# A change to a kernel

A Trainium2 kernel in raw Bass. Each change is traced through the code before it is run; then its result is given, and at the end why.

## The inputs

From the reference program:

~~~python
D_MODEL = 1024
BATCH = 1
SEQ = 1024
DEPTH = 1
CHUNK = 64
HEAD_DIM = 64
PLE_DIM = 256
EPS = 1e-6
A_HEADS = 8
A_KV_HEADS = 2
A_GROUP = A_HEADS // A_KV_HEADS
A_WINDOW = 128
A_BAND_CHUNKS = A_WINDOW // CHUNK
A_WIDTH = A_HEADS * HEAD_DIM
A_QKV = (A_HEADS + 2 * A_KV_HEADS) * HEAD_DIM
B_HEADS = 16
B_HEAD_DIM = 64
B_WIDTH = B_HEADS * B_HEAD_DIM
B_GROUPS = 2
B_STATE = 128
B_CONV = 4
B_XBC = B_WIDTH + 2 * B_GROUPS * B_STATE
B_IN = B_WIDTH + B_XBC + B_HEADS
C_HEADS = 8
C_WIDTH = C_HEADS * HEAD_DIM
C_LEFT_CHUNKS = 8
C_BAND_CHUNKS = C_LEFT_CHUNKS + 1
C_REL_FUTURE = CHUNK - 1
C_REL_PAST = 256
C_REL_SIZE = C_REL_FUTURE + C_REL_PAST + 1
C_QKV = 3 * C_WIDTH
MIX_WIDTH = A_WIDTH + B_WIDTH + C_WIDTH
IN_WIDTH = A_QKV + B_IN + C_QKV
PEER_HEADS = 8
PEER_KEYS = 128
PEER_EXPERTS = PEER_KEYS * PEER_KEYS
PEER_KEY_DIM = 256
PEER_TOPK = 16
PEER_TOKEN_BLOCK = 128
kernel_name = "hybrid_stream_swa_ssd_chunkrel_peer"
~~~

The reference program's inputs, by name, type and shape:

~~~text
x: float32 [1, 1024, 1024]
p: float32 [1, 1, 1024, 256]
mix_norm: float32 [1, 1024]
w_in: float32 [1, 1024, 4880]
a_q_norm: float32 [1, 64]
a_k_norm: float32 [1, 64]
a_sinks: float32 [1, 8]
a_out_norm: float32 [1, 512]
b_conv_w: float32 [1, 4, 1536]
b_conv_b: float32 [1, 1536]
b_dt_bias: float32 [1, 16]
b_a_log: float32 [1, 16]
b_d: float32 [1, 16]
b_out_norm: float32 [1, 1024]
c_q_norm: float32 [1, 64]
c_k_norm: float32 [1, 64]
c_rel_bias: float32 [1, 8, 320]
c_out_norm: float32 [1, 512]
w_out: float32 [1, 2048, 1024]
ffn_norm: float32 [1, 1024]
peer_w_query: float32 [1, 1024, 2048]
peer_sub_keys: float32 [1, 8, 2, 128, 128]
peer_u: float32 [1, 16384, 1024]
peer_v: float32 [1, 16384, 1024]
ple_norm: float32 [1, 1024]
ple_w_gate: float32 [1, 1024, 1024]
ple_w_proj: float32 [1, 256, 1024]
~~~

## The kernel

This version passes the check below. Parts that the changes do not touch are left out, as marked.

~~~python
from contextlib import ExitStack
import numpy as np
import concourse.bass as bass
from concourse import mybir
F32 = mybir.dt.float32
U32 = mybir.dt.uint32
ALU = mybir.AluOpType
ACT = mybir.ActivationFunctionType
AX = mybir.AxisListType
P = 128
SEQ, D = 1024, 1024
TILES = SEQ // P
DCH = D // P
CHUNK, HD = 64, 64
# ... lines 15 to 19 left out
B_WIDTH, B_HEADS, B_GROUPS, B_CONV = 1024, 16, 2, 4
# ... lines 21 to 28 left out
PH, PK, PKD, TOPK = 8, 128, 256, 16
KK = PH * TOPK
GT = 2
GROUPS = TILES // GT
NG = GT * P
RW, UNIT, WCH = 4, 512, 4
RU, RV, Q = 6, 8, 4
# ... lines 36 to 38 left out
EDGE = 4
LAG = 12
PART = 2 * TOPK
# ... lines 42 to 49 left out
class Chain:
    def __init__(self, eng, sem):
        self.eng, self.sem, self.n = eng, sem, 0
    def link(self, ins):
        self.n += 1
        ins.then_inc(self.sem, 1)
        self.eng.wait_ge(self.sem, self.n)
def blend(*lists):
    at = [((i + 0.5) / len(steps), n, i) for n, steps in enumerate(lists) for i in range(len(steps))]
    return [lists[n][i] for _, n, i in sorted(at)]
def tiles_of(g):
    return range(g * GT, g * GT + GT)
# ... lines 62 to 67 left out
    for n, (_, t) in enumerate(c_items(g, half)):
# ... lines 69 to 73 left out
def a_steps(g):
    pairs = [(t, p) for t in tiles_of(g) for p in range(A_PAIRS)]
    out = [("a_s", *pairs[0]), ("a_s", *pairs[1]), ("a_t", *pairs[0])]
    for i, (t, p) in enumerate(pairs):
        if i + 2 < len(pairs):
            out.append(("a_s", *pairs[i + 2]))
        out.append(("a_v", t, p))
        if p == A_PAIRS - 1:
            out.append(("a_o", t))
        if i + 1 < len(pairs):
            out.append(("a_t", *pairs[i + 1]))
    return out
def project(g, unit):
    return [("p", g, unit, half) for half in range(2)]
def projected_steps(g):
    turn = lambda kind: [("c_turn", t, kind) for t in tiles_of(g)]
    sub = [("sub", j) for j in range(4)] if g == 0 else []
    return ([("p", g, "akv", 1)] + project(g, "aq") + [("root", g, "a")] + project(g, "ck") + sub + [("a_k", g)]
            + [("a_turn", t) for t in tiles_of(g)] + [("root", g, "ck")] + project(g, "cq") + turn("ck") + [("root", g, "cq")]
            + project(g, "cv") + turn("cq"))
def c_steps(g):
    out = []
    for half in range(2):
        items, units = c_items(g, half), c_units(g, half)
        out += [("c_s", g, half, 0), ("c_s", g, half, 1)]
        ahead = 2
        for u, parts in enumerate(units):
            out.append(("c_u", g, half, u))
            for n, k in parts:
                if k == items[n][1] and ahead < len(items):
                    out.append(("c_s", g, half, ahead))
                    ahead += 1
            if u:
                out.append(("c_v", g, half, u - 1))
        out += [("c_v", g, half, len(units) - 1), ("c_o", g, half)]
    return out
def x_steps(g):
    out = [("dt", g), ("dt_soft", g)]
    for c in range(XCH):
        out.append(("x", g, c))
# ... lines 114 to 125 stand in the diff
    return [(c, first + i) for first in (0, 2) for c in range(2) for i in range(2)]
def o_steps(g):
    return [("o", g, c, part) for c, part in o_order(g)]
def query_steps(g, units):
    out = []
    for u in units:
        out += project(g, f"q{u}")
        out += [(st, t, u) for st in ("q_t", "q_s") for t in tiles_of(g)]
# ... lines 134 to 145 stand in the diff
            n2_t=1.2, q_t=1.2, q_s=1.2)
def slot_steps(n):
    t, h, s = n // KK, n // TOPK % PH, n % TOPK
# ... lines 149 to 192 left out
def beside_slots():
# ... lines 194 to 199 left out
    for g, (begin, end) in zip(range(1, GROUPS), FRONT_SPANS):
        steps = front_steps(g) + query_steps(g, range(QUERY_UNITS))
        cost = np.cumsum([PACE.get(st[0], 0.2) for st in steps])
        n, first, last = begin, slot_time(begin), slot_time(end)
# ... lines 204 to 225 left out
        self.filled, self.copied, self.banks, self.used = {}, {}, {}, {}
        self.last, self.held, self.turn = {}, {}, 0
# ... lines 228 to 235 left out
        self.filled[name] = self.filled.get(name, 0) + counted
        self.copied[name] = begin + copies
# ... lines 238 to 247 left out
def plan_banks():
    plan = BankPlan()
    copies_of = dict(akv=3, aq=2, ck=2, cq=2, cv=1)
    singles = dict(n1_t=1, sub=1, a_k=GT, a_turn=1, c_turn=1, a_t=1, c_u=1, x=3, z=1, dt=1, cs=5, b_turn=2, b_cb=2, b_off=1, b_diag=1,
                   b_state=1, y_t=1, n2_t=1, q_t=1, q_s=1, rows=1, w_turn=1, g_p=1, g_t=1)
# ... lines 253 to 277 left out
        elif kind in ("a_s", "c_s"):
# ... lines 279 to 287 left out
        elif kind in ("g_mm", "g_ple") and at[1] == 0:
            plan.take((kind, at[0]), pool, 2, 1, hold=(kind == "g_ple" and at[0] == LAST))
        elif kind in singles:
# ... lines 291 to 298 left out
class Trunk:
    def __init__(self, nc, ctx, io):
# ... lines 301 to 310 left out
        self.ps = ctx.enter_context(nc.psum_tensor("ps", [P, 8, 512], F32))
# ... lines 312 to 319 left out
        self.eps = sb("eps", [P, 1])
# ... lines 321 to 336 left out
        self.cs = sb("cs", [P, HB])
# ... lines 338 to 341 left out
        self.ms = sb("ms", [P, 10])
# ... lines 343 to 355 left out
        self.seg = cut(8192, 2048).rearrange("p (h l) -> p h l", l=P)
# ... lines 357 to 361 left out
        self.x_in = in_yT(2048, 2048).rearrange("p (b n) -> p b n", n=D)
# ... lines 363 to 365 left out
        self.c_bias = in_yT(2304, 1280).rearrange("p (b n) -> p b n", n=C_KEYS)
        self.q = in_yT(0, 1024).rearrange("p (b n) -> p b n", n=UNIT)
        self.sc = in_yT(1024, 1024).rearrange("p (b n) -> p b n", n=UNIT)
        self.xn = arena(6144, 2048).rearrange("p (t n) -> p t n", n=D)
# ... lines 370 to 382 left out
        self.xdt = arena(2048, 1024)
        self.xend = arena(3072, 1024)
        self.y_b = arena(4096, 2048).rearrange("p (t n) -> p t n", n=B_WIDTH)
# ... lines 386 to 389 left out
        self.un = arena(3072, 2048).rearrange("p (t n) -> p t n", n=D)
# ... lines 391 to 397 left out
        self.wg = cut(0, 8192).rearrange("p (c n) -> p c n", n=D)
        self.wp = cut(8192, 2048).rearrange("p (c n) -> p c n", n=D)
# ... lines 400 to 402 left out
        self.hg = cut(17408, 2048).rearrange("p (b n) -> p b n", n=D)
        self.p_tok = cut(19456, PLE)
        self.p_T = cut(19712, PLE).rearrange("p (c n) -> p c n", n=P)
        self.v_more = cut(20480, MORE_V * D).rearrange("p (b n) -> p b n", n=D)
# ... lines 407 to 412 stand in the diff
        self.s_in = sb("s_in", [P, 2, 2 * PK])
        self.top = sb("top", [P, 2, TOPK])
# ... lines 415 to 422 left out
        self.halves = sb("halves", [P, 2, TOPK])
# ... lines 424 to 436 left out
        self.after = dram("after", (SEQ, D))
        self.scores = dram("scores", (TILES * PH, P, 2 * PK))
        self.cs_rows = dram("cs_rows", (TILES * B_HEADS, P))
# ... lines 440 to 450 left out
        for at in [0, c0 + C_WIDTH, c0, c0 + 2 * C_WIDTH] + [x0 + UNIT * j for j in range(3)] + [z0 + UNIT * j for j in range(2)]:
# ... lines 452 to 469 left out
        self.filled = {p: sem(f"filled_{p}") for p in used}
        self.copied = {p: sem(f"copied_{p}") for p in used}
        self.w_in = [sem(f"w{b}_in") for b in range(RW)]
        self.x_here = [sem(f"x{b}_in") for b in range(2)]
        self.bias_in = [sem(f"c_bias{b}_in") for b in range(2)]
# ... lines 475 to 478 left out
        self.h_in = [sem(f"h{b}_in") for b in range(2)]
        self.h_out = [sem(f"h{b}_out") for b in range(2)]
        self.un_out = [sem(f"un{b}_out") for b in range(2)]
        self.sc_out = [sem(f"scores{b}_out") for b in range(2)]
        (self.mix_in, self.gains_in, self.rows_in, self.taps_in, self.sub_in, self.row_in, self.consts_made, self.a_dist, self.ext_made,
         self.ext_out, self.skew_out, self.skew_cut, self.a_bias_out, self.a_bias_in, self.sub_out, self.sub_here, self.rows_ready,
         self.qk_ready, self.zeroed, self.steps_made, self.row_gain_in, self.act_link, self.dve_link, self.w_free, self.n1_root,
# ... lines 486 to 492 stand in the diff
         self.stored) = (sem(name) for name in (
            "mix_in gains_in rows_in taps_in sub_in row_in consts_made a_dist ext_made "
            "ext_out skew_out skew_cut a_bias_out a_bias_in sub_out sub_here rows_ready "
            "qk_ready zeroed steps_made row_gain_in act_link dve_link w_free n1_root "
# ... lines 497 to 503 stand in the diff
            "stored").split())
    def u_slot(self, n):
        if n < GROW_U:
            return self.u_ring[:, n % RU, :], self.u_in[n % RU], n // RU * 16 + 16
        turn, slot = divmod(n - GROW_U, RU + MORE_U)
# ... lines 509 to 514 stand in the diff
            c, part = o_order(g)[i - U_O]
            i = U_O + 4 * c + part
        return self.blocks[i]
    def v_slot(self, n):
        if n < GROW_V:
            return self.v_ring[:, n % RV, :], self.v_in[n % RV], n // RV * 16 + 16
# ... lines 521 to 523 left out
        return self.v_ring[:, slot - MORE_V, :], self.v_in[slot - MORE_V], (GROW_V // RV + turn) * 16 + 16
def sync_program(nc, sp, k, io):
# ... lines 526 to 529 left out
    def filled(key):
        b = k.bank[key]
        sp.wait_ge(k.filled[b.place], b.n + 1)
    def copied(key):
        b = k.bank[key]
        sp.wait_ge(k.copied[b.place], b.done)
# ... lines 536 to 600 left out
    def before_out(g):
        copied(("y_t", "b", g * GT + GT - 1, 1))
        for lt in range(GT):
            sp.dma_start(k.h[:, lt, :], rows(x, g * GT + lt)).then_inc(k.h_in[lt], 16)
        sp.dma_start(k.gain_row, io["ffn_norm"][0].partition_broadcast(P)).then_inc(k.row_gain_in, 16)
        sp.wait_ge(k.sub_out, 16)
        sp.dma_start(k.skT.rearrange("p h k -> p (h k)"), k.sub_all).then_inc(k.sub_here, 16)
    def keep_tiles(g):
        for t in tiles_of(g):
            sp.wait_ge(k.un_full, t + 1)
            sp.dma_start(rows(k.un_all, t), k.un[:, t % GT, :]).then_inc(k.un_out[t % GT], 16)
# ... lines 612 to 627 left out
        if kk >= 2:
            sp.wait_ge(k.idx_full, kk - 1)
        sp.dma_start(k.s_in[:, kk % 2, :], k.scores[kk]).then_inc(k.sc_here[kk % 2], 16)
# ... lines 631 to 639 stand in the diff
        if t:
            sp.wait_ge(k.after_out, 16 * t)
        sp.dma_start(k.tile_io[:], rows(k.stream, t)).then_inc(k.res_here, 16)
# ... lines 643 to 663 left out
    for step in whole_program(LATER["SP"]):
# ... lines 665 to 680 left out
        elif kind == "c_bias":
# ... lines 682 to 688 left out
            if n % GT == GT - 1 and i + 2 < C_HEADS:
                copied(step)
                load_c_bias(g, i + 2)
# ... lines 692 to 698 stand in the diff
        elif kind == "n2":
            keep_tiles(*at)
# ... lines 701 to 708 left out
        elif kind == "add" and at[0] < LAST:
# ... lines 710 to 722 left out
def gpsimd_program(nc, pool, k, io):
# ... lines 724 to 726 left out
    fill.link(nc.gpsimd.affine_select(out=k.ident[:], in_=k.ident[:], compare_op=ALU.not_equal, fill=1.0, base=0,
                                      pattern=[[-1, P]], channel_multiplier=1))
    fill.link(nc.gpsimd.memset(k.tri[:], 1.0))
    fill.link(nc.gpsimd.affine_select(out=k.tri[:], in_=k.tri[:], compare_op=ALU.is_ge, fill=0.0, base=0,
                                      pattern=[[1, P]], channel_multiplier=-1))
# ... lines 732 to 741 left out
        for lt in range(GT):
# ... lines 743 to 747 left out
    def gather_u(n):
# ... lines 749 to 757 left out
        row, here, _ = k.u_slot(n)
        nc.gpsimd.indirect_dma_start(row, None, io["peer_u"][0],
                                     bass.IndirectOffsetOnAxis(ap=k.idx_u[:, t % 2, j:j + 1], axis=0)).then_inc(here, 16)
    def gather_v(n):
# ... lines 762 to 770 left out
        row, here, _ = k.v_slot(n)
# ... lines 772 to 779 left out
def scalar_program(nc, act, k):
    chain = Chain(act, k.act_link)
    act_fn = nc.scalar.activation
    def filled(key):
        b = k.bank[key]
        act.wait_ge(k.filled[b.place], b.n + 1)
        return b, k.place[b.place], k.copied[b.place]
    def copied(key):
        b = k.bank[key]
        act.wait_ge(k.copied[b.place], b.done)
    def root(mean, width):
        return act_fn(mean, mean, ACT.Sqrt, bias=k.eps[:, 0:1], scale=1.0 / width)
    def n1(g):
        if g:
# ... lines 794 to 806 stand in the diff
        act_fn(k.sub_T[:, 4 * j:4 * j + 4, :], ps.rearrange("p (a k) -> p a k", k=PK), ACT.Copy).then_inc(copied_, 1)
    def squares(g, unit, lt, src, n, copied_):
# ... lines 809 to 811 left out
        act_fn(k.sq[:, o % 2, 0:n], src, ACT.Square).then_inc(copied_, 1)
    def project(g, unit, half):
        if half == 0:
            return
        for lt, t in enumerate(tiles_of(g)):
            _, ps, copied_ = filled(("p", g, unit, lt))
            if unit == "akv":
                squares(g, unit, lt, ps[:, 0:P], P, copied_)
                act_fn(k.kn_a[:, lt, :], ps[:, 0:P], ACT.Copy).then_inc(copied_, 1)
                act_fn(k.v_a[:, t % 3, :], ps[:, P:2 * P], ACT.Copy).then_inc(copied_, 1)
            elif unit == "aq":
                squares(g, unit, lt, ps, UNIT, copied_)
                act_fn(k.qn_a[:, lt].rearrange("p a s d -> p s a d"), ps.rearrange("p (s a d) -> p s a d", s=2, d=HD),
                       ACT.Copy).then_inc(copied_, 1)
            elif unit == "cv":
                if g == 0:
                    act.wait_ge(k.sub_out, 16)
                act_fn(k.v_c[:, t % 6, :], ps, ACT.Copy).then_inc(copied_, 1)
            elif unit in ("ck", "cq"):
                squares(g, unit, lt, ps, UNIT, copied_)
                act_fn(k.cn[:, "kq".index(unit[1]), lt, :], ps, ACT.Copy).then_inc(copied_, 1)
            else:
                act_fn(k.q[:, lt, :], ps, ACT.Copy).then_inc(copied_, 1)
    def head_roots(g, kind):
        last = k.sq_no[g, "aq" if kind == "a" else kind, GT - 1]
        act.wait_ge(k.sq_sum, last + 1)
        at, n = dict(a=(0, 20), ck=(20, 16), cq=(36, 16))[kind]
# ... lines 839 to 841 left out
    def a_k(g):
        if g == 0:
            gains()
        _, ps, copied_ = filled(("a_k", g))
        for lt, t in enumerate(tiles_of(g)):
            act_fn(k.kT_a[:, t % 3, :], ps[:, lt * P:(lt + 1) * P], ACT.Copy, scale=k.qk_gain[:, 1:2]).then_inc(copied_, 1)
    def a_turn(t):
        _, ps, copied_ = filled(("a_turn", t))
        lt = t % GT
        act_fn(k.qT_a[:, :, lt * P:(lt + 1) * P], ps.rearrange("p (a n) -> p a n", n=P), ACT.Copy, scale=k.qk_gain[:, 0:1]).then_inc(copied_, 1)
    def c_turn(t, kind):
        _, ps, copied_ = filled(("c_turn", t, kind))
        lt = t % GT
# ... lines 855 to 858 left out
        o, lt = t * A_PAIRS + p, t % GT
# ... lines 860 to 865 left out
    def copy_turned(key, no, n):
        _, ps, copied_ = filled(key)
# ... lines 868 to 870 left out
        part = k.a_sink[:, t % GT, :]
# ... lines 872 to 874 left out
        o, lt = (g * 2 + half) * 8 + n, t % GT
        act.wait_ge(k.c_neg_full, o + 1)
        part = k.c_logits[:, o % 2, 0:len(c_keys(t)) * P]
        act_fn(part, part, ACT.Exp, bias=k.c_neg[:, lt, i:i + 1], accum_out=k.c_sum[:, lt, i:i + 1]).then_inc(k.c_p_full, 1)
    def x_copy(g, c):
        _, ps, copied_ = filled(("x", g, c))
# ... lines 881 to 889 left out
        act_fn(k.xbc[:, c, :], ps[:, 0:NG], ACT.Identity, scale=k.taps[:, c, B_CONV - 1:B_CONV],
               bias=k.conv_bias[:, c:c + 1]).then_inc(copied_, 1)
        act.wait_ge(k.raw_full, o + 1)
        act_fn(k.hist[:, c, :], ps[:, NG - B_CONV + 1:NG], ACT.Copy).then_inc(copied_, 1)
    def x_silu(g):
        act.wait_ge(k.conv_full, (g + 1) * XCH)
        act_fn(k.xbc, k.xbc, ACT.Silu).then_inc(k.silu_full, 1)
    def dt_soft(g):
        if g == 0:
            act.wait_ge(k.rows_in, 48)
            act_fn(k.rows[:, 1, :], k.rows[:, 1, :], ACT.Exp).then_inc(k.rows_ready, 1)
        act.wait_ge(k.dt_soft, g + 1)
        chain.link(act_fn(k.soft[:, 1, :], k.soft[:, 1, :], ACT.Exp, scale=-1.0))
        act_fn(k.soft[:, 1, :], k.soft[:, 1, :], ACT.Ln, bias=1.0).then_inc(k.dt_exp, 1)
    def cs(g):
        b, ps, copied_ = filled(("cs", g))
        n = GT * B_HEADS
        if g:
            act.wait_ge(k.cs_out, 16 * g)
        act_fn(k.cs[:], ps[:, 0:n], ACT.Copy).then_inc(copied_, 1)
        act_fn(k.csT[:], ps[0:n, P:2 * P], ACT.Copy).then_inc(copied_, 1)
        act_fn(k.from_start[:], ps[:, 0:n], ACT.Exp).then_inc(copied_, 1)
        act_fn(k.whole[:], ps[:, 2 * P:2 * P + n], ACT.Exp).then_inc(copied_, 1)
        act.wait_ge(copied_, b.done)
        act_fn(k.to_end[:], k.to_end[:], ACT.Exp).then_inc(k.tables_full, 1)
    def z(t, u):
        _, ps, copied_ = filled(("z", t, u))
        if t < GT:
            act.wait_ge(k.a_bias_out, 16)
        act_fn(k.z[:, t % GT, u * UNIT:(u + 1) * UNIT], ps, ACT.Copy).then_inc(copied_, 1)
    def y_n(g):
# ... lines 921 to 925 left out
        for i, part in enumerate(parts):
            chain.link(act_fn(k.junk, part, ACT.Square, accum_out=k.ms[:, 2 + i:3 + i]))
        root(k.ms[:, 2:6], 512).then_inc(k.yn_root, 1)
        act.wait_ge(k.yn_rs, g + 1)
# ... lines 930 to 943 stand in the diff
    def z_silu(g):
        for t in tiles_of(g):
# ... lines 946 to 972 stand in the diff
        act_fn(k.uT[:, 4 * half:4 * half + 4, lt * P:(lt + 1) * P], ps.rearrange("p (c n) -> p c n", n=P), ACT.Copy).then_inc(copied_, 1)
    def q_t(t, u):
        _, ps, copied_ = filled(("q_t", t, u))
        act_fn(k.qT[:, t % GT, :], ps, ACT.Copy).then_inc(copied_, 1)
    def q_s(t, u):
        _, ps, copied_ = filled(("q_s", t, u))
# ... lines 979 to 981 left out
        act_fn(k.sc[:, t % GT, :], ps, ACT.Copy).then_inc(copied_, 1)
    def g_exp(kk):
# ... lines 984 to 986 left out
        act_fn(k.gexp[:], k.best[:], ACT.Exp, bias=k.negbest[:, 0:1], accum_out=k.gsum[:, 0:1]).then_inc(k.gexp_full, 1)
    def keep_un(t):
# ... lines 989 to 994 left out
        act_fn(k.un_ps, k.tile_io[:], ACT.Copy).then_inc(k.un_kept, 1)
    def gelu(m):
        act.wait_ge(k.u_free, (m + 1) * PART)
        part = k.dots[:, m // PARTS % 2, m % PARTS * PART:(m % PARTS + 1) * PART]
        act_fn(part, part, ACT.Gelu).then_inc(k.gelu_full, 1)
    def w_turn(m):
        _, ps, copied_ = filled(("w_turn", m))
        act_fn(k.wT[:], ps[:, 0:PART], ACT.Copy).then_inc(copied_, 1)
    spread = k.spread[:, 32:].rearrange("k (b c q m) -> k b c q m", b=2, c=EDGE, q=Q)
    def spread_weights(b):
# ... lines 1005 to 1009 left out
        for s in range(Q):
            own = slice(s * PART, (s + 1) * PART)
            src = k.wT[own, :].rearrange("k (q c) -> k c q", q=Q)[:, b % 2 * EDGE:(b % 2 + 1) * EDGE, :]
# ... lines 1013 to 1022 left out
    def g_p(t):
        _, ps, copied_ = filled(("g_p", t))
        act_fn(k.p_T, ps[:, 0:PLE].rearrange("p (c n) -> p c n", n=P), ACT.Copy).then_inc(copied_, 1)
    def g_sig(t):
        _, ps, copied_ = filled(("g_mm", t))
# ... lines 1028 to 1030 left out
        act_fn(k.gate, ps, ACT.Sigmoid, scale=k.g_ms[:, 0:1]).then_inc(copied_, 1)
# ... lines 1032 to 1102 left out
def vector_program(nc, dve, k):
    chain = Chain(dve, k.dve_link)
    tt, ts, stt = nc.vector.tensor_tensor, nc.vector.tensor_scalar, nc.vector.scalar_tensor_tensor
# ... lines 1106 to 1109 left out
    def filled(key):
        b = k.bank[key]
        dve.wait_ge(k.filled[b.place], b.n + 1)
        return b, k.place[b.place], k.copied[b.place]
    def copied(key):
        b = k.bank[key]
        dve.wait_ge(k.copied[b.place], b.done)
# ... lines 1117 to 1138 left out
    def inverse(rooted, count, part, done):
        dve.wait_ge(rooted, count)
        nc.vector.reciprocal(part, part).then_inc(done, 1)
# ... lines 1142 to 1144 left out
        _, ps, copied_ = filled(("n1_t", t, half))
        lt = t % GT
# ... lines 1147 to 1149 left out
        for lt in range(GT):
# ... lines 1151 to 1155 left out
    def head_roots(g, kind):
        dve.wait_ge(k.rooted, k.root_no["root", g, kind] + 1)
        at, n = dict(a=(0, 20), ck=(20, 16), cq=(36, 16))[kind]
        chain.link(nc.vector.reciprocal(k.hm[:, at:at + n], k.hm[:, at:at + n]))
        for lt in range(GT):
            if kind == "a":
# ... lines 1162 to 1166 left out
                scale = k.hm[:, lt * 10:lt * 10 + 8].rearrange("p (s a) -> p s a", s=2).unsqueeze(3).broadcast_to([P, 2, 4, HD])
# ... lines 1168 to 1172 left out
    def a_s(t, p):
        b, ps, copied_ = filled(("a_s", t, p))
        o, (g, lt) = t * A_PAIRS + p, divmod(t, GT)
# ... lines 1176 to 1181 left out
        for side in range(2):
            i = p + 4 * side
            nc.vector.tensor_tensor_reduce(
                out=k.a_logits[:, o % 2, side, 0:n], in0=ps[:, side * 512:side * 512 + n], in1=k.a_bias[:, i, 2 * P - n:],
                scale=1.0, scalar=k.sink[:, i:i + 1], op0=ALU.add, op1=ALU.max, accum_out=k.a_max[:, lt, i:i + 1]).then_inc(copied_, 1)
# ... lines 1187 to 1190 left out
        lt = t % GT
# ... lines 1192 to 1202 left out
        b, ps, copied_ = filled(("c_s", g, half, no))
        i, t = c_items(g, half)[no]
        o, lt, n = (g * 2 + half) * 8 + no, t % GT, len(c_keys(t)) * P
# ... lines 1206 to 1211 left out
    def c_o(g, half):
# ... lines 1213 to 1217 left out
        for lt in range(GT):
            ins = tt(heads(k.y_c[:, lt, half * 256:(half + 1) * 256]), heads(k.place[b.place][:, lt * 256:(lt + 1) * 256]),
                     spread_heads(k.c_sum[:, lt, half * 4:half * 4 + 4], 4), ALU.mult)
            ins.then_inc(k.copied[b.place], 1)
    def x_conv(g, c):
# ... lines 1223 to 1225 left out
        for j in range(B_CONV - 1):
            ins = stt(a, k.raw[:, c % 2, j:j + NG], k.taps[:, c, j:j + 1], a, ALU.mult, ALU.add)
# ... lines 1228 to 1230 left out
    def dt(g):
        _, ps, copied_ = filled(("dt", g))
# ... lines 1233 to 1235 left out
    def dt_soft(g):
# ... lines 1237 to 1244 left out
        stt(by_tile(k.dtA[:]), by_tile(k.dt[:]), -1.0, row_of(1), ALU.mult, ALU.mult).then_inc(k.dtA_full, 1)
    def cs(g):
        b, ps, copied_ = filled(("cs", g))
        n = GT * B_HEADS
        dve.wait_ge(copied_, b.begin + 4)
        tt(k.to_end[:], ps[:, 2 * P:2 * P + n], k.cs[:], ALU.subtract).then_inc(copied_, 1)
    def of_heads(table, t, c):
        at = t % GT * B_HEADS + c * 8
        return spread_heads(table[:, at:at + 8], 8)
    def b_turn(t, c):
        _, ps, copied_ = filled(("b_turn", t, c))
        cols = slice(c * B_HALF, (c + 1) * B_HALF)
        tt(heads(k.xdt[:, cols]), heads(ps), of_heads(k.dt, t, c), ALU.mult).then_inc(copied_, 1)
        tt(heads(k.y_b[:, t % GT, cols]), heads(ps), spread_heads(k.rows[:, 2, c * 8:c * 8 + 8], 8), ALU.mult).then_inc(copied_, 1)
    def b_cb(t):
        b, ps, copied_ = filled(("b_cb", t))
        dve.wait_ge(copied_, b.begin + 1)
        tt(heads(k.cbm, P), heads(ps[:, 2 * P:4 * P], P), k.tri[:].unsqueeze(1).broadcast_to([P, B_GROUPS, P]), ALU.mult).then_inc(copied_, 1)
    def b_off(t, c):
        g, o = t // GT, t * B_GROUPS + c
        b, ps, copied_ = filled(("b_off", t, c))
# ... lines 1266 to 1268 left out
        tt(heads(k.xend[:, cols]), heads(ps), of_heads(k.from_start, t, c), ALU.mult).then_inc(copied_, 1)
        tt(heads(k.state[:, cols]), heads(k.state[:, cols]), of_heads(k.whole, t, c), ALU.mult).then_inc(k.state_full, 1)
# ... lines 1271 to 1277 stand in the diff
        y = k.y_b[:, t % GT, cols]
        tt(y, y, k.xend[:, cols], ALU.add).then_inc(k.off_added, 1)
        dve.wait_ge(k.off_added, o + 1)
        tt(heads(k.xend[:, cols]), heads(k.xdt[:, cols]), of_heads(k.to_end, t, c), ALU.mult).then_inc(k.xend_full, 1)
    def b_diag(t, c):
        _, ps, copied_ = filled(("b_diag", t, c))
        y = k.y_b[:, t % GT, c * B_HALF:(c + 1) * B_HALF]
        tt(y, ps, y, ALU.add).then_inc(copied_, 1)
    def b_state(t, c):
        _, ps, copied_ = filled(("b_state", t, c))
# ... lines 1288 to 1319 stand in the diff
        chain.link(nc.vector.max_index(idx[:, 0:8], vals[:, 0:8], src))
        chain.link(nc.vector.match_replace(scratch, vals[:, 0:8], src, -3e38))
        chain.link(nc.vector.max(vals[:, 8:16], scratch))
        chain.link(nc.vector.max_index(idx[:, 8:16], vals[:, 8:16], scratch))
    def top(kk, step):
# ... lines 1325 to 1329 left out
        elif step == 2:
            chain.link(nc.vector.tensor_copy(k.top_f[:], k.top_i[:]))
            chain.link(tt(k.cand[:], k.top[:, 0, :].unsqueeze(2).broadcast_to([P, TOPK, TOPK]),
# ... lines 1333 to 1349 left out
        else:
            par, at = kk // PH % 2, kk % PH * TOPK
            if kk >= 2 * PH:
                b = k.bank["rows", (kk - 2 * PH) // 2]
                dve.wait_ge(k.filled[b.place], b.n + 1)
                _, here, count = k.u_slot((kk - 2 * PH + 1) * TOPK - 1)
# ... lines 1356 to 1362 left out
        at = kk % PH * TOPK
        ts(k.gates[:, kk // PH % 2, at:at + TOPK], k.gexp[:], k.gsum[:, 0:1], None, ALU.mult).then_inc(k.gates_full, 1)
    def rows_of_values(m):
        _, ps, copied_ = filled(("rows", m))
        if m >= 2:
            _, here, count = k.v_slot((m - 1) * PART - 1)
            dve.wait_ge(here, count)
        nc.vector.tensor_copy(k.idx_v[:, m % 2, :], ps[:, 0:PART]).then_inc(copied_, 1)
    def dot(n):
# ... lines 1372 to 1376 left out
        nc.vector.tensor_tensor_reduce(out=row, in0=row, in1=k.un_ps, scale=1.0, scalar=0.0, op0=ALU.mult, op1=ALU.add,
                                       accum_out=k.dots[:, t % 2, j:j + 1]).then_inc(k.u_free, 1)
    def weigh(m):
# ... lines 1380 to 1384 left out
        t, part = m // PARTS, slice(m % PARTS * PART, (m % PARTS + 1) * PART)
        tt(k.weights[:, part], k.dots[:, t % 2, part], k.gates[:, t % 2, part], ALU.mult).then_inc(k.weights_full, 1)
    def add_values(t):
# ... lines 1388 to 1394 left out
        tt(dst, k.acc_ps, k.tile_io[:], ALU.add).then_inc(k.sum_full, 1)
    def g_t(t, half):
        _, ps, copied_ = filled(("g_t", t, half))
        tt(k.fT[:, half * 4:half * 4 + 4, :], ps.rearrange("p (c n) -> p c n", n=P),
           k.ple_gain[:, half * 4:half * 4 + 4].unsqueeze(2).broadcast_to([P, 4, P]), ALU.mult).then_inc(copied_, 1)
    def g_out(t):
        b, ps, copied_ = filled(("g_ple", t))
        copied(("g_mm", t))
        tt(k.gate, ps, k.gate, ALU.mult).then_inc(copied_, 1)
        dve.wait_ge(copied_, b.done)
        tt(k.hg[:, t % 2, :], k.hg[:, t % 2, :], k.gate, ALU.add).then_inc(k.g_done, 1)
    for step in whole_program(LATER["DVE"]):
        kind, *at = step
# ... lines 1408 to 1414 stand in the diff
            square_sums(at[0], at[1])
            if step == ("p", 0, "akv", 1):
# ... lines 1417 to 1419 left out
        elif kind == "root":
# ... lines 1421 to 1435 left out
        elif kind == "cs":
            cs(*at)
        elif kind == "y_n":
            inverse(k.yn_root, at[0] + 1, k.ms[:, 2:6], k.yn_rs)
        elif kind == "b_turn":
            b_turn(*at)
        elif kind == "b_cb":
            b_cb(*at)
        elif kind == "b_off":
            b_off(*at)
        elif kind == "b_diag":
# ... lines 1447 to 1456 stand in the diff
            o(*at)
        elif kind == "n2":
            n2(*at)
# ... lines 1460 to 1477 left out
def tensor_program(nc, pe, k):
    mm, turn = nc.tensor.matmul, nc.tensor.transpose
# ... lines 1480 to 1489 left out
    def copied(key):
        b = k.bank[key]
        pe.wait_ge(k.copied[b.place], b.done)
# ... lines 1493 to 1500 left out
        ps, filled = open_(("n1_t", t, half))
# ... lines 1502 to 1508 left out
        ps, filled = open_(("sub", j))
# ... lines 1510 to 1532 left out
        for lt, t in enumerate(tiles_of(g)):
# ... lines 1534 to 1542 left out
        ps, filled = open_(("a_k", g))
        for lt in range(GT):
# ... lines 1545 to 1549 left out
        ps, filled = open_(("a_turn", t))
# ... lines 1551 to 1555 left out
        ps, filled = open_(("c_turn", t, kind))
# ... lines 1557 to 1565 left out
        ps, filled = open_(("a_s", t, p))
# ... lines 1567 to 1575 left out
        ps, filled = open_(("a_t", t, p))
# ... lines 1577 to 1582 left out
    def a_v(t, p):
        copied(("a_t", t, p))
        ps, _ = open_(("a_out", t)) if p == 0 else again(("a_out", t))
# ... lines 1586 to 1592 left out
    def y_t(which, t, half):
        g = t // GT
        if which == "b":
            pe.wait_ge(k.bn_full, t + 1)
            src = k.y_b[:, t % GT, half * 512:(half + 1) * 512]
        else:
            pe.wait_ge(k.yn_full, 2 * GT * g + "ac".index(which) * GT + t % GT + 1)
            src = (k.y_a if which == "a" else k.y_c)[:, t % GT, :]
        ps, filled = open_(("y_t", which, t, half))
# ... lines 1602 to 1608 left out
        ps, filled = open_(("c_s", g, half, no))
# ... lines 1610 to 1613 left out
    def c_u(g, half, u):
        parts, items = c_units(g, half)[u], c_items(g, half)
        first = (g * 2 + half) * 8
        pe.wait_ge(k.c_p_full, first + parts[-1][0] + 1)
        ps, filled = open_(("c_u", g, half, u))
# ... lines 1619 to 1622 left out
    def c_v(g, half, u):
# ... lines 1624 to 1628 left out
        ps, _ = again(("c_out", g, half)) if u else open_(("c_out", g, half))
# ... lines 1630 to 1638 left out
        ps, filled = open_(("x", g, c))
# ... lines 1640 to 1645 left out
        ps, filled = open_(("dt", g))
        for lt in range(GT):
# ... lines 1648 to 1651 left out
    def cs(g):
        pe.wait_ge(k.dtA_full, g + 1)
        ps, filled = open_(("cs", g))
# ... lines 1655 to 1657 left out
        mm(ps[:, 2 * P:2 * P + n], k.ones[:], k.dtA[:], start=True, stop=True).then_inc(filled, 1)
    def b_turn(t, c):
        pe.wait_ge(k.silu_full, t // GT + 1)
        ps, filled = open_(("b_turn", t, c))
# ... lines 1662 to 1664 left out
    def b_cb(t):
        ps, filled = open_(("b_cb", t))
        for c in range(B_GROUPS):
            turn(ps[:, c * P:(c + 1) * P], k.xbc[:, 8 + c, cols(t)], ident)
        for c in range(B_GROUPS):
            last = mm(ps[:, (2 + c) * P:(3 + c) * P], k.xbc[:, 8 + c, cols(t)], k.xbc[:, 8 + B_GROUPS + c, cols(t)], start=True, stop=True)
# ... lines 1671 to 1673 left out
    def b_off(t, c):
        if t:
            copied(("b_state", t - 1, c))
        else:
            pe.wait_ge(k.zeroed, 3)
        ps, filled = open_(("b_off", t, c))
        mm(ps, k.xbc[:, 8 + B_GROUPS + c, cols(t)], k.state[:, half_of_b(c)], start=True, stop=True).then_inc(filled, 1)
    def b_diag(t, c):
        pe.wait_ge(k.m_full, t * B_GROUPS + c + 1)
# ... lines 1683 to 1689 stand in the diff
        copied(("b_cb", t))
        ps, filled = open_(("b_state", t, c))
        mm(ps, k.bnat[:, c * P:(c + 1) * P], k.xend[:, half_of_b(c)], start=True, stop=True).then_inc(filled, 1)
    def z(t, u):
        w = [block(t // GT, U_Z + 2 * u + half) for half in range(2)]
        ps, filled = open_(("z", t, u))
        for c in range(DCH):
            last = mm(ps, k.uT[:, c, cols(t)], w[c // WCH][:, c % WCH, :], start=(c == 0), stop=(c == DCH - 1))
# ... lines 1698 to 1703 left out
        for lt, t in enumerate(tiles_of(g)):
# ... lines 1705 to 1713 left out
        ps, filled = open_(("n2_t", t, half))
# ... lines 1715 to 1720 left out
        ps, filled = open_(("q_t", t, u))
# ... lines 1722 to 1727 left out
        ps, filled = open_(("q_s", t, u))
# ... lines 1729 to 1738 left out
        ps, filled = open_(("rows", m))
# ... lines 1740 to 1742 left out
        ps, filled = open_(("w_turn", m))
        turn_part(ps, k.weights[:, m % PARTS * PART:(m % PARTS + 1) * PART]).then_inc(filled, 1)
    def values(t, c):
# ... lines 1746 to 1753 left out
        for j in range(Q):
            _, here, count = k.v_slot(t * P + c * Q + j)
            pe.wait_ge(here, count)
        for half in range(2):
            for j in range(Q):
                row, _, _ = k.v_slot(t * P + c * Q + j)
# ... lines 1760 to 1765 left out
        ps, filled = open_(("g_p", t))
# ... lines 1767 to 1774 left out
        ps, filled = open_(("g_t", t, half))
# ... lines 1776 to 1785 left out
        ps, filled = again(("g_mm", t))
# ... lines 1787 to 1795 left out
        ps, filled = again(("g_ple", t))
# ... lines 1797 to 1905 left out
~~~

## The check

Each version is built for the chip and then run in the instruction-level simulator with its race detector on. The run must end, and the outputs must be finite and agree with the reference within bounds. A version can fail by a data race, a semaphore race, a deadlock, NaN or inf, wrong values, a read of memory that it has not written, or a refusal by the build. The simulator fills memory that was never written with NaN and refuses most reads of bytes that still belong to an earlier tile. The race detector takes semaphore waits and drains, with what follows from them, as order. Queue order serves between TensorE's matmuls and transposes, except in the row-tile case below; on another engine it does not order a compute instruction's write after an earlier compute instruction's read, whatever the distance. It also counts as data races, when nothing orders them, two engines on one PSUM bank and 32-partition quadrant, reads included; two matmuls from different row tiles of one tiling mode into one bank and quadrant; and two Pool instructions in which different Q7 cores both read or both write the same 16 partitions, the cores being counted from each operand's start partition. A wait on an engine's compute instruction covers its earlier compute instructions. Most reads of SBUF or PSUM bytes last written under another tensor's name are refused, padding included.

## Change 1, to the kernel above

~~~diff
--- before.py
+++ after.py
@@ -114,12 +114,9 @@
         if c == 1:
             out.append(("cs", g))
     return out
-def scan_steps(g):
-    out = []
-    for t in tiles_of(g):
-        halves = lambda kind: [(kind, t, c) for c in range(B_GROUPS)]
-        out += [("b_seg", t)] + halves("b_turn") + [("b_cb", t)] + halves("b_off") + halves("b_diag") + halves("b_state")
-    return out
+def scan_steps(t):
+    halves = lambda kind: [(kind, t, c) for c in range(B_GROUPS)]
+    return [("b_seg", t)] + halves("b_turn") + [("b_cb", t)] + halves("b_off") + halves("b_diag") + halves("b_state")
 def o_order(g):
     if g:
         return [(c, part) for c in range(2) for part in range(4)]
@@ -134,12 +131,20 @@
     return out
 def front_steps(g):
     out = [("n1", g)] + [("n1_t", t, half) for t in tiles_of(g) for half in range(2)]
-    out += projected_steps(g) + blend(a_steps(g), x_steps(g)) + [("x_silu", g), ("c_bias", g, 0), ("c_bias", g, 1)]
-    out += blend(c_steps(g), [("z", t, u) for u in range(2) for t in tiles_of(g)]) + [("y_n", g)]
-    beside = 4 if g == 0 else 0
-    out += [("y_t", which, t, 0) for which in "ac" for t in tiles_of(g)]
-    out += blend(scan_steps(g), o_steps(g)[:beside]) + [("z_silu", g), ("b_n", g)]
-    out += [("y_t", "b", t, half) for t in tiles_of(g) for half in range(2)] + o_steps(g)[beside:]
+    out += projected_steps(g) + blend(a_steps(g), x_steps(g))
+    silu, bias = [("x_silu", g)], [("c_bias", g, 0), ("c_bias", g, 1)]
+    c, z, o = c_steps(g), [("z", t, u) for u in range(2) for t in tiles_of(g)], o_steps(g)
+    first, second = (scan_steps(t) for t in tiles_of(g))
+    gated = [[("z_gate", t), ("b_n", t)] for t in tiles_of(g)]
+    turned = [[("y_t", "b", t, half) for half in range(2)] for t in tiles_of(g)]
+    mixed = [("y_t", which, t, 0) for which in "ac" for t in tiles_of(g)]
+    if g == 0:
+        out += bias + c[:2] + z[:1] + silu + blend(c[2:], z[1:3]) + [("y_n", g)] + z[3:] + mixed
+        out += first[:6] + [("z_silu", g)] + o[:1] + first[6:] + gated[0] + second[:6] + o[1:2] + second[6:] + gated[1]
+        out += turned[0] + o[2:4] + turned[1] + o[4:]
+    else:
+        out += silu + bias + blend(c, z) + [("y_n", g)] + mixed + first + second + [("z_silu", g)] + gated[0] + gated[1]
+        out += turned[0] + turned[1] + o
     return out + [("n2", g)] + [("n2_t", t, half) for t in tiles_of(g) for half in range(2)]
 PACE = dict(n1=3.0, n1_t=1.2, p=4.7, a_k=0.7, a_turn=1.2, c_turn=1.2, a_s=0.9, a_t=1.2, a_v=0.9, c_s=1.2, c_u=1.2, c_v=0.9, x=3.7,
             dt=1.8, cs=0.4, z=4.7, y_n=3.0, b_turn=1.2, b_cb=1.0, b_off=0.6, b_diag=3.5, b_state=0.6, y_t=1.2, b_n=4.0, o=4.7, n2=4.0,
@@ -407,6 +412,7 @@
         self.u_more = [cut(10240 + b * D, D) for b in range(4)] + [cut(20480 + MORE_V * D, D)]
         self.u_ring = sb("u_ring", [P, RU, D])
         self.v_ring = sb("v_ring", [P, RV, D])
+        self.seg_early = self.v_ring[:, 0:2, :].rearrange("p b (h l) -> p (b h) l", l=P)
         self.tile_io = sb("tile_io", [P, D])
         self.spread = sb("spread", [P, 32 + 2 * EDGE * Q * 32])
         self.wT = sb("wT", [P, PART])
@@ -486,7 +492,7 @@
          self.n1_rs, self.xn_full, self.sq_sum, self.rooted, self.hn_full, self.a_neg_full, self.a_p_full, self.se_full, self.se_exp,
          self.pv_done, self.c_neg_full, self.c_p_full, self.yn_root, self.yn_rs, self.yn_full, self.bn_root, self.bn_rs, self.bn_full,
          self.raw_full, self.conv_full, self.silu_full, self.dt_soft, self.dt_exp, self.dt_done, self.dtA_full, self.tables_full,
-         self.cs_out, self.seg_in, self.seg_exp, self.seg_rel, self.m_full, self.xend_full, self.off_added, self.state_full,
+         self.cs_out, self.seg_in, self.seg1_in, self.seg_exp, self.seg_rel, self.m_full, self.xend_full, self.off_added, self.state_full,
          self.z_full, self.gated, self.n2_root, self.n2_rs, self.un_full, self.un_here, self.un_kept,
          self.idx_full, self.best_full, self.gexp_full, self.gates_full, self.u_free, self.v_free, self.gelu_full, self.weights_full,
          self.spread_full, self.res_here, self.sum_full, self.after_out, self.wg_in, self.p_in, self.g_root, self.g_rs, self.g_done,
@@ -497,7 +503,7 @@
             "n1_rs xn_full sq_sum rooted hn_full a_neg_full a_p_full se_full se_exp "
             "pv_done c_neg_full c_p_full yn_root yn_rs yn_full bn_root bn_rs bn_full "
             "raw_full conv_full silu_full dt_soft dt_exp dt_done dtA_full tables_full "
-            "cs_out seg_in seg_exp seg_rel m_full xend_full off_added state_full "
+            "cs_out seg_in seg1_in seg_exp seg_rel m_full xend_full off_added state_full "
             "z_full gated n2_root n2_rs un_full un_here un_kept "
             "idx_full best_full gexp_full gates_full u_free v_free gelu_full weights_full "
             "spread_full res_here sum_full after_out wg_in p_in g_root g_rs g_done "
@@ -509,6 +515,8 @@
         if slot < MORE_U:
             return self.u_more[slot], self.u_in[RU + slot], turn * 16 + 16
         return self.u_ring[:, slot - MORE_U, :], self.u_in[slot - MORE_U], (GROW_U // RU + turn) * 16 + 16
+    def seg_of(self, t):
+        return self.seg_early if t == 1 else self.seg
     def block_src(self, u):
         g, i = divmod(u, UNITS)
         if U_O <= i < U_Q:
@@ -631,9 +639,12 @@
     def seg_rows(t):
         g, lt = divmod(t, GT)
         sp.wait_ge(k.cs_out, 16 * (g + 1))
+        src = k.cs_rows[t * B_HEADS:(t + 1) * B_HEADS, :].rearrange("h l -> (h l)").partition_broadcast(P)
+        if t == 1:
+            sp.dma_start(k.v_ring[:, 0:2, :].rearrange("p b n -> p (b n)"), src).then_inc(k.seg1_in, 16)
+            return
         filled(("b_diag", t - 1, 1) if lt else ("z", t + GT - 1, 1))
-        src = k.cs_rows[t * B_HEADS:(t + 1) * B_HEADS, :].rearrange("h l -> (h l)")
-        sp.dma_start(k.seg.rearrange("p h l -> p (h l)"), src.partition_broadcast(P)).then_inc(k.seg_in, 16)
+        sp.dma_start(k.seg.rearrange("p h l -> p (h l)"), src).then_inc(k.seg_in, 16)
     def residual_in(t):
         sp.wait_ge(k.un_kept, min(t + 1, LAST) + 1)
         sp.wait_ge(k.h_out[t % GT], 16 * (t // GT + 1))
@@ -692,7 +703,9 @@
         elif kind == "cs":
             copied(step)
             sp.dma_start(k.cs_rows[at[0] * GT * B_HEADS:(at[0] + 1) * GT * B_HEADS, :], k.csT[:]).then_inc(k.cs_out, 16)
-        elif kind == "b_seg":
+        elif kind == "y_n" and at[0] == 0:
+            seg_rows(1)
+        elif kind == "b_seg" and at[0] != 1:
             seg_rows(*at)
         elif kind == "y_t" and at[0] == "b" and at[1] % GT == GT - 1 and at[2]:
             before_out(at[1] // GT)
@@ -794,13 +807,15 @@
             for lt in range(GT):
                 act.wait_ge(k.h_out[lt], 16 * g)
                 act.wait_ge(k.un_out[lt], 16 * g)
+        else:
+            chain.link(act_fn(k.ms[:, 0:1], k.eps[:], ACT.Sqrt, bias=k.eps[:, 0:1], scale=1.0))
         for lt in range(GT):
             act.wait_ge(k.x_here[lt], 16 * (g + 1))
-            ins = act_fn(k.xn[:, lt, :], k.x_in[:, lt, :], ACT.Square, accum_out=k.ms[:, lt:lt + 1])
-            chain.link(ins)
-        root(k.ms[:, 0:2], D).then_inc(k.n1_root, 1)
-        act.wait_ge(k.n1_rs, g + 1)
+            mean = k.ms[:, lt:lt + 1]
+            chain.link(act_fn(k.xn[:, lt, :], k.x_in[:, lt, :], ACT.Square, accum_out=mean))
+            root(mean, D).then_inc(k.n1_root, 1)
         for lt in range(GT):
+            act.wait_ge(k.n1_rs, GT * g + lt + 1)
             act_fn(k.xn[:, lt, :], k.x_in[:, lt, :], ACT.Copy, scale=k.ms[:, lt:lt + 1]).then_inc(k.xn_full, 1)
     def sub(j):
         _, ps, copied_ = filled(("sub", j))
@@ -930,14 +945,17 @@
         for i, part in enumerate(parts):
             act_fn(part, part, ACT.Copy, scale=k.ms[:, 2 + i:3 + i]).then_inc(k.yn_full, 1)
     def b_seg(t):
-        act.wait_ge(k.seg_in, 16 * (t + 1))
-        lt = t % GT
+        if t == 1:
+            act.wait_ge(k.seg1_in, 16)
+        else:
+            act.wait_ge(k.seg_in, 16 * max(t, 1))
+        lt, seg = t % GT, k.seg_of(t)
         for hd in range(B_HEADS):
             at = lt * B_HEADS + hd
-            last = act_fn(k.seg[:, hd, :], k.seg[:, hd, :], ACT.Relu, bias=k.cs[:, at:at + 1], scale=-1.0)
+            last = act_fn(seg[:, hd, :], seg[:, hd, :], ACT.Relu, bias=k.cs[:, at:at + 1], scale=-1.0)
         last.then_inc(k.seg_rel, 1)
         act.wait_ge(k.seg_rel, t + 1)
-        act_fn(k.seg, k.seg, ACT.Exp, scale=-1.0).then_inc(k.seg_exp, 1)
+        act_fn(seg, seg, ACT.Exp, scale=-1.0).then_inc(k.seg_exp, 1)
     def b_cb(t):
         _, ps, copied_ = filled(("b_cb", t))
         act_fn(k.bnat, ps[:, 0:2 * P], ACT.Copy).then_inc(copied_, 1)
@@ -946,27 +964,24 @@
             for u in range(2):
                 copied(("z", t, u))
         act_fn(k.z, k.z, ACT.Silu).then_inc(k.z_full, 1)
-    def b_n(g):
-        act.wait_ge(k.gated, GT * (g + 1))
-        for c in range(B_GROUPS):
-            copied(("b_state", g * GT + GT - 1, c))
-        if g:
-            act.wait_ge(k.bn_full, GT * g)
-        for lt in range(GT):
-            chain.link(act_fn(k.xend, k.y_b[:, lt, :], ACT.Square, accum_out=k.ms[:, 6 + lt:7 + lt]))
-        root(k.ms[:, 6:8], B_WIDTH).then_inc(k.bn_root, 1)
-        act.wait_ge(k.bn_rs, g + 1)
-        for lt in range(GT):
-            act_fn(k.y_b[:, lt, :], k.y_b[:, lt, :], ACT.Copy, scale=k.ms[:, 6 + lt:7 + lt]).then_inc(k.bn_full, 1)
+    def b_n(t):
+        act.wait_ge(k.gated, t + 1)
+        if t >= GT:
+            act.wait_ge(k.bn_full, t - 1)
+        lt = t % GT
+        y, mean = k.y_b[:, lt, :], k.ms[:, 6 + lt:7 + lt]
+        chain.link(act_fn(k.z[:, lt, :], y, ACT.Square, accum_out=mean))
+        root(mean, B_WIDTH).then_inc(k.bn_root, 1)
+        act.wait_ge(k.bn_rs, t + 1)
+        act_fn(y, y, ACT.Copy, scale=mean).then_inc(k.bn_full, 1)
     def n2(g):
         for lt in range(GT):
             copied(("o", g, 1, lt))
-        if g:
-            for lt in range(GT):
+            if g:
                 act.wait_ge(k.un_out[lt], 16 * g)
-        for lt in range(GT):
-            chain.link(act_fn(k.un[:, lt, :], k.h[:, lt, :], ACT.Square, accum_out=k.ms[:, 8 + lt:9 + lt]))
-        root(k.ms[:, 8:10], D).then_inc(k.n2_root, 1)
+            mean = k.ms[:, 8 + lt:9 + lt]
+            chain.link(act_fn(k.un[:, lt, :], k.h[:, lt, :], ACT.Square, accum_out=mean))
+            root(mean, D).then_inc(k.n2_root, 1)
     def n2_t(t, half):
         _, ps, copied_ = filled(("n2_t", t, half))
         lt = t % GT
@@ -1271,7 +1286,7 @@
         if c == 0:
             dve.wait_ge(k.seg_exp, t + 1)
             copied(("b_cb", t))
-        part = k.seg[:, c * 8:c * 8 + 8, :]
+        part = k.seg_of(t)[:, c * 8:c * 8 + 8, :]
         tt(part, part, k.cbm[:, c * P:(c + 1) * P].unsqueeze(1).broadcast_to([P, 8, P]), ALU.mult).then_inc(k.m_full, 1)
         dve.wait_ge(copied_, b.done)
         copied(("b_turn", t, c))
@@ -1288,32 +1303,33 @@
         dve.wait_ge(k.state_full, t * B_GROUPS + c + 1)
         part = k.state[:, c * B_HALF:(c + 1) * B_HALF]
         tt(part, ps, part, ALU.add).then_inc(copied_, 1)
-    def z_gate(g):
-        dve.wait_ge(k.z_full, g + 1)
-        for t in tiles_of(g):
-            for c in range(B_GROUPS):
-                copied(("b_diag", t, c))
-            y = k.y_b[:, t % GT, :]
-            tt(y, y, k.z[:, t % GT, :], ALU.mult).then_inc(k.gated, 1)
+    def z_gate(t):
+        dve.wait_ge(k.z_full, t // GT + 1)
+        for c in range(B_GROUPS):
+            copied(("b_diag", t, c))
+        y = k.y_b[:, t % GT, :]
+        tt(y, y, k.z[:, t % GT, :], ALU.mult).then_inc(k.gated, 1)
     def y_t(which, t, half):
         _, ps, copied_ = filled(("y_t", which, t, half))
         lt = t % GT
         at = dict(a=0, b=4 + 4 * half, c=12)[which]
         tt(k.yT[:, at:at + 4, lt * P:(lt + 1) * P], ps.rearrange("p (c n) -> p c n", n=P),
            k.out_gain[:, at:at + 4].unsqueeze(2).broadcast_to([P, 4, P]), ALU.mult).then_inc(copied_, 1)
+    def o_half(g, c, lt):
+        _, ps, copied_ = filled(("o", g, c, lt))
+        dve.wait_ge(k.h_in[lt], 16 * (g + 1))
+        h = k.h[:, lt, c * UNIT:(c + 1) * UNIT]
+        tt(h, ps, h, ALU.add).then_inc(copied_, 1)
     def o(g, c, part):
-        if part < 3:
-            return
-        for lt in range(GT):
-            _, ps, copied_ = filled(("o", g, c, lt))
-            dve.wait_ge(k.h_in[lt], 16 * (g + 1))
-            h = k.h[:, lt, c * UNIT:(c + 1) * UNIT]
-            tt(h, ps, h, ALU.add).then_inc(copied_, 1)
+        if c == 0 and part == 3:
+            for lt in range(GT):
+                o_half(g, c, lt)
     def n2(g):
         dve.wait_ge(k.row_gain_in, 16 * (g + 1))
-        inverse(k.n2_root, g + 1, k.ms[:, 8:10], k.n2_rs)
-        dve.wait_ge(k.n2_rs, g + 1)
         for lt in range(GT):
+            o_half(g, 1, lt)
+            inverse(k.n2_root, GT * g + lt + 1, k.ms[:, 8 + lt:9 + lt], k.n2_rs)
+            dve.wait_ge(k.n2_rs, GT * g + lt + 1)
             stt(k.un[:, lt, :], k.h[:, lt, :], k.ms[:, 8 + lt:9 + lt], k.gain_row, ALU.mult, ALU.mult).then_inc(k.un_full, 1)
     def sixteen_best(vals, idx, src, scratch):
         chain.link(nc.vector.max(vals[:, 0:8], src))
@@ -1408,7 +1424,8 @@
         if kind == "n1":
             if at[0] == 0:
                 make_a_bias()
-            inverse(k.n1_root, at[0] + 1, k.ms[:, 0:2], k.n1_rs)
+            for lt, t in enumerate(tiles_of(at[0])):
+                inverse(k.n1_root, t + 1, k.ms[:, lt:lt + 1], k.n1_rs)
         elif kind == "n1_t":
             n1_t(*at)
         elif kind == "p" and at[1] in ("akv", "aq", "ck", "cq") and at[2]:
@@ -1447,10 +1464,10 @@
             b_diag(*at)
         elif kind == "b_state":
             b_state(*at)
-        elif kind == "z_silu":
+        elif kind == "z_gate":
             z_gate(*at)
         elif kind == "b_n":
-            inverse(k.bn_root, at[0] + 1, k.ms[:, 6:8], k.bn_rs)
+            inverse(k.bn_root, at[0] + 1, k.ms[:, 6 + at[0] % GT:7 + at[0] % GT], k.bn_rs)
         elif kind == "y_t":
             y_t(*at)
         elif kind == "o":
@@ -1683,7 +1700,7 @@
         ps, filled = open_(("b_diag", t, c))
         for j in range(8):
             hd = c * 8 + j
-            last = mm(ps[:, j * HD:(j + 1) * HD], k.seg[:, hd, :], k.xdt[:, hd * HD:(hd + 1) * HD], start=True, stop=True)
+            last = mm(ps[:, j * HD:(j + 1) * HD], k.seg_of(t)[:, hd, :], k.xdt[:, hd * HD:(hd + 1) * HD], start=True, stop=True)
         last.then_inc(filled, 1)
     def b_state(t, c):
         pe.wait_ge(k.xend_full, t * B_GROUPS + c + 1)
~~~

### Trace

1. Hunks in order.
   - `scan_steps` works per tile. `front_steps` reorders group 0: c_bias, two `c_s` and one z come before `x_silu`, and gating becomes per tile. Four o steps are spread through the scan and the y_t steps.
   - `seg_early` views `v_ring[:, 0:2, :]`. `seg1_in` and `seg_of` are new.
   - SP: tile 1's cs rows go to `v_ring` at `y_n`.
   - ACT: a warming Sqrt into `ms[:, 0:1]`, per-tile n1, `b_seg` with two buffers, `b_n` per tile with its junk output in `z`, per-tile n2.
   - DVE: seg choice, `z_gate(t)`, `o_half`, n2 fused with the c=1 additions, per-tile reciprocals for n1 and b_n.
   - PE: `b_diag` reads `seg_of(t)`.

2. Shapes of `seg_early`. Two rows of D=1024 with l=128 give 2·8 = 16 heads of 128, the shape of `seg`. The DMA writes `k.v_ring[:, 0:2, :]` flattened to 2048 elements, and the source is 16·128 = 2048 broadcast over 128 partitions. Writer and reader use the name `v_ring`, so no foreign-name read arises.

3. Counts of the seg semaphores. The DMAs on `seg_in` are t=0, 2, 3, .... ACT waits `16 * max(t, 1)`: t=0 gives 16, t=2 gives 32 (second DMA), t=3 gives 48, t=7 gives 112 (seventh). Tile 1 waits 16 on its own `seg1_in`. Each later `seg_in` DMA waits for PE progress past the previous tile (`b_diag(t-1,1)` or `z(t+1,1)`), and that progress lies behind the earlier `seg_exp`. Two in-flight increments cannot mix.

4. Can `seg_early` meet `gather_v`? The first rows of values need `idx_v`, written by `rows_of_values(0)` after `filled(("rows", 0))`. That PE instruction follows `b_diag(1,1)`, and a wait on it covers the earlier PE reads. The ACT and DVE writes come before `b_diag`. Closed at the far end. At the near end the DMA waits `cs_out >= 16`. Any earlier user of `v_ring` would be in left-out lines; none is printed.

5. Reuse of `seg`. Tile 0 waits for `z(1,1)`. z is ordered (0,0), (1,0), (0,1), (1,1), so `z[3:]` is `z(1,1)` and still precedes `first`. Tile 2 waits for `z(3,1)`, long after `b_diag(0,1)`. Tile 3 waits for `b_diag(2,1)`. Ordered.

6. n1 counts. ACT increments `n1_root` once per tile: 1, 2 for g=0 and 7, 8 for g=3. DVE waits `t + 1` and increments `n1_rs`; ACT waits `GT * g + lt + 1`. They match. The warming Sqrt is linked, so the Square's accumulator write to `ms[:, 0:1]` follows its completion. It reads `eps` earlier than `root` did. The setup wait is in left-out lines, but `x_here` and the printed n1 lines never ordered `eps`, so that wait must stand before n1. Later Squares write `ms[:, 1:2]` while DVE inverts column 0: disjoint.

7. `b_n(t)`. Square writes `k.z[:, lt, :]` after `gated >= t + 1`, so DVE's read of that row is complete, and `z_silu` is complete by `z_full`. `z_gate(1)` reads row 1 while ACT writes row 0: disjoint. The removed `b_state` waits guarded `xend`, which is no longer written here. For t=2 the wait is `bn_full >= 1`, for t=3 it is 2, for t=7 it is 6: in each case the earlier Copy reading that ms column is done. DVE inverts column `6 + t % 2` after `bn_root >= t + 1`. Consistent.

8. Could group 0's scan deadlock? `first[:6]` is b_seg, two b_turn, b_cb and two b_off; then come `z_silu`, o(0,0), b_diag and b_state. ACT performs z_silu, then `b_n(0)` waits for `gated` 1. DVE reaches `z_gate(0)` after b_diag and b_state of tile 0, which need PE only. ACT then does `b_seg(1)`, and DVE's `b_off(1,0)` waits `seg_exp >= 2`. No back edge. y_t for tile 0 waits `bn_full >= 1`, already behind it.

9. Is o fed in time? o_order(0) is (0,0), (0,1), (1,0), (1,1), (0,2), (0,3), (1,2), (1,3). The first four already preceded the b turns, and they now run later. The last four follow both `turned` lists. The weight block order is unchanged.

10. Group 0's `c_s` before `x_silu`. ACT's exp waits on `c_neg_full`, from DVE, which has finished its conv steps. `x_silu` waits `conv_full >= XCH`, also from DVE and earlier in its order. Whether `load_c_bias` waits on silu lies in left-out lines; its region is in yT and not `xbc`, so no printed line gives it a reason.

11. n2. ACT waits `copied(("o", g, 1, lt))`, so both halves of `h[lt]` are added (c=0 was earlier on DVE). DVE adds lt=0, waits `n2_root >= 2g+1`, inverts, waits, writes un[0], then adds lt=1. ACT needs only o(…,0) for its first root: no circle. un[0] is arena 3072–4096, the bytes of xend; un[1] is 4096–5120, the bytes of `y_b[:, 0]`. Their PE readers (b_state, y_t) precede the o filling that DVE waited for, and earlier DVE accesses are covered by the same copied count. Un-out waits remain for g≥1.

12. Delayed evacuation of c=1. Its banks are now freed at step n2, not at o part 3. For g=0 the next step is n2 itself, so n2_t opens after it. For g≥1, slot steps may fall between o(1,3) and n2. Would PE open an o bank for a slot step whose DVE part precedes n2? That would be a circle. The planner's release and the interleaving are in left-out lines; nothing printed shows such a reuse, yet the risk stays open.

13. z_gate waits for both b_diag copies before its in-place multiply, and `b_off`, `b_diag` and `b_state` are otherwise unchanged. All new operands on ACT, DVE and PE are SBUF and legal. `before_out` waits for the last y_t copy, which follows `bn_full` 2 and thus the new Squares into z.

14. Weighing. The riskiest new access is tile 1's cs rows in `v_ring`, closed against the gathers by `filled(("rows", 0))` behind `b_diag(1,1)`. The remaining doubt is the late bank release in step 12, a possible deadlock with no printed support. The forecast is that the version passes.

Verdict before the run: it passes the check (chance of passing: 77 in 100).

### Result

The version passed the check. It also gave the right result on a Trainium2 chip.

## Why change 1 passed

A near version read memory that it had not written, or went out of bounds:

~~~text
RuntimeError: Attempt to read data for sbuf tensor ms (id: 31) accessed memory that's uninitialized
~~~

From that version to this one:

~~~diff
--- before.py
+++ after.py
@@ -809,5 +809,5 @@
                 act.wait_ge(k.un_out[lt], 16 * g)
         else:
-            chain.link(root(k.ms[:, 0:2], D))
+            chain.link(act_fn(k.ms[:, 0:1], k.eps[:], ACT.Sqrt, bias=k.eps[:, 0:1], scale=1.0))
         for lt in range(GT):
             act.wait_ge(k.x_here[lt], 16 * (g + 1))
~~~

The easiest place to break is the first access to `ms` in group 0. The added ACT instruction is a warming Sqrt that runs before any Square has filled a mean. It is kept right by its input operand: `act_fn(k.ms[:, 0:1], k.eps[:], ACT.Sqrt, bias=k.eps[:, 0:1], scale=1.0)` reads only `eps` and merely writes `ms[:, 0:1]`.

The near version had `chain.link(root(k.ms[:, 0:2], D))` there. `root` is `act_fn(mean, mean, ACT.Sqrt, ...)`, so it reads its own target. At g == 0 nothing printed has yet written `ms`, and the first Square comes after it in the ACT program. The message names exactly that tensor, "sbuf tensor ms", as uninitialized. The rule is the check's own: a version can fail by a read of memory that it has not written, as this activation's read of `ms` did.

The dummy result does no harm. `chain.link` makes ACT wait for it, and the lt=0 Square then writes its accumulator over column 0 before the real `root(mean, D)` reads it. Column 1 is untouched until the lt=1 Square. The fill of `eps` and the wait on it are not printed; the pass shows that they come first.

The new use of `v_ring` for tile 1 also holds. ACT waits for `seg1_in` 16, and the last reader, `b_diag(1,1)`, precedes `rows` on TensorE.

The trace in hindsight. Step 6 decided the place that the near run tests: it noted that the warming Sqrt reads `eps` and is linked. It never asked whether `ms` had been written, and step 14 ranked `v_ring` as the riskiest access instead.

Step 8 is false in "which need PE only": DVE's `b_state` also waits on `k.state_full`, which DVE itself raises in `b_off`. The step also leaves out that `z_gate` waits on `k.z_full`, which ACT raises. Neither makes a circle, since `b_off` precedes `b_state` on DVE and `z_silu` precedes `b_n(0)` on ACT.

Steps 4, 6, 10 and 12 rested in part on left-out lines: earlier users of `v_ring`, the wait for `eps`, `load_c_bias`, and the bank planner. The pass settles these for this build, the late release of the c=1 banks in `n2` included: no deadlock.

To carry over. When an instruction is added ahead of an engine's first real work, to warm it, check each operand it reads for an earlier writer, and remember that an in-place helper such as `root` reads its target.
